# A change to a kernel

A Trainium2 kernel in raw Bass. Each change is traced through the code before it is run; then its result is given, and at the end why.

## The inputs

From the reference program:

~~~python
D_MODEL = 1024
BATCH = 1
SEQ = 128
DEPTH = 2
DEC_BATCH = 1
DEC_SEQ = 512
PAST_LEN = 128
GRID_W = 64
EPS = 1e-6
CONV_W = 512
CONV_K = 3
GLA_HEADS = 4
GLA_DK = 128
GLA_DV = 128
GLA_QK_W = GLA_HEADS * GLA_DK
GLA_W = GLA_HEADS * GLA_DV
GLA_RANK = 16
GLA_TAU = 16.0
GLA_CHUNK = 64
ATT_HEADS = 8
ATT_KV_HEADS = 2
ATT_GROUP = ATT_HEADS // ATT_KV_HEADS
HEAD_DIM = 64
ATT_W = ATT_HEADS * HEAD_DIM
KV_W = ATT_KV_HEADS * HEAD_DIM
WINDOW = 128
BLOCK = 128
ROPE_THETA = 10000.0
N_BRANCH = 3
BRANCH_W = 512
N_EXPERT_GROUPS = 4
EXPERTS_PER_GROUP = 4
N_EXPERTS = N_EXPERT_GROUPS * EXPERTS_PER_GROUP
TOP_K = 2
D_EXPERT = 256
SPLITS = (CONV_W, CONV_W, CONV_W, GLA_QK_W, GLA_QK_W, GLA_W, GLA_W, GLA_RANK, GLA_RANK, ATT_W, KV_W, KV_W, D_MODEL, D_MODEL, D_MODEL)
N_IN = sum(SPLITS)
NEG_INF = -1e30
kernel_name = "hybrid_diffusion_prefix_step"
_drawn_inputs = setup_inputs
def setup_inputs(seed: int = 0) -> dict:
    key = jax.random.key(seed)
    ks = jax.random.split(key, 27)
    D = D_MODEL
    def nrm(i, shape, scale):
        return jax.random.normal(ks[i], shape, jnp.float32) * scale
    return {
        "x_prompt": nrm(0, (BATCH, SEQ, D), 1.0),
        "x_sample": nrm(1, (DEC_BATCH, DEC_SEQ, D), 1.0),
        "state_gla": nrm(2, (DEC_BATCH, DEPTH, 2, GLA_HEADS, GLA_DK, GLA_DV), 0.5),
        "cache_k": nrm(3, (DEC_BATCH, DEPTH, PAST_LEN, ATT_KV_HEADS, HEAD_DIM), 1.0),
        "cache_v": nrm(4, (DEC_BATCH, DEPTH, PAST_LEN, ATT_KV_HEADS, HEAD_DIM), 1.0),
        "c": nrm(5, (DEC_BATCH, D), 1.0),
        "c_ctx": nrm(6, (D,), 1.0),
        "w_ada": nrm(7, (DEPTH, D, 6 * D), 0.5 * D ** -0.5),
        "b_ada": nrm(8, (DEPTH, 6 * D), 0.02),
        "norm1_g": 1.0 + nrm(9, (DEPTH, D), 0.02),
        "norm2_g": 1.0 + nrm(10, (DEPTH, D), 0.02),
        "w_in": nrm(11, (DEPTH, D, N_IN), D ** -0.5),
        "conv_w": nrm(12, (DEPTH, CONV_K, CONV_W), CONV_K ** -0.5),
        "gla_w_gate": nrm(13, (DEPTH, 2, GLA_RANK, GLA_QK_W), GLA_RANK ** -0.5),
        "gla_b_gate": 1.0 + nrm(14, (DEPTH, 2, GLA_QK_W), 0.5),
        "gla_norm_g": 1.0 + nrm(15, (DEPTH, GLA_W), 0.02),
        "attn_sink": nrm(16, (DEPTH, ATT_HEADS), 0.5),
        "w_branch": nrm(17, (DEPTH, N_BRANCH, BRANCH_W, D), BRANCH_W ** -0.5),
        "w_out": nrm(18, (DEPTH, D, D), D ** -0.5),
        "w_route_group": nrm(19, (DEPTH, D, N_EXPERT_GROUPS), D ** -0.5),
        "b_route_group": nrm(20, (DEPTH, N_EXPERT_GROUPS), 0.01),
        "w_route_expert": nrm(21, (DEPTH, D, N_EXPERTS), D ** -0.5),
        "b_route_expert": nrm(22, (DEPTH, N_EXPERTS), 0.01),
        "w_exp_gate": nrm(23, (DEPTH, N_EXPERTS, D, D_EXPERT), D ** -0.5),
        "w_exp_up": nrm(24, (DEPTH, N_EXPERTS, D, D_EXPERT), D ** -0.5),
        "w_exp_down": nrm(25, (DEPTH, N_EXPERTS, D_EXPERT, D), D_EXPERT ** -0.5),
        "final_norm_g": 1.0 + nrm(26, (D,), 0.02),
    }
def setup_inputs(seed=0):
    import zlib
    import numpy as np
    out = dict(_drawn_inputs(seed))
    spreads = {}
    factors = {'state_gla': 8.0,
     'cache_k': 3.459,
     'cache_v': 3.142,
     'norm2_g': 3.519,
     'gla_norm_g': 5.393,
     'attn_sink': 8.0,
     'b_route_group': 8.0,
     'b_route_expert': 8.0,
     'final_norm_g': 2.796}
    for name, (base, spread) in spreads.items():
        noise = np.random.default_rng([zlib.crc32(name.encode()), seed]).standard_normal(out[name].shape)
        drawn = base * np.exp(spread * noise) if base else spread * noise
        out[name] = jnp.asarray(drawn.astype(out[name].dtype))
    for name, factor in factors.items():
        out[name] = (out[name] * factor).astype(out[name].dtype)
    return out
~~~

## The kernel

This version passes the check below. Parts that the changes do not touch are left out, as marked.

~~~python
from contextlib import ExitStack
import numpy as np
import concourse.bass as bass
import concourse.mybir as mybir
F32 = mybir.dt.float32
F32R = mybir.dt.float32r
I32 = mybir.dt.int32
BF16 = mybir.dt.bfloat16
U32 = mybir.dt.uint32
ALU = mybir.AluOpType
ACT = mybir.ActivationFunctionType
AX = mybir.AxisListType
P = 128
DEPTH, D = 2, 1024
KC = D // P
SAMPLE, PROMPT = 512, 128
TOK = SAMPLE + PROMPT
TILES = TOK // P
# ... lines 19 to 37 left out
SPLITS = (CONV_W, CONV_W, CONV_W, HEADS * DK, HEADS * DK, HEADS * DV, HEADS * DV, RANK, RANK, AH * HD, KVH * HD, KVH * HD, D, D, D)
# ... lines 39 to 68 left out
def layer_items(l):
# ... lines 70 to 79 left out
    if l + 1 < DEPTH:
# ... lines 81 to 92 left out
ITEMS = [layer_items(l) for l in range(DEPTH)]
# ... lines 94 to 119 left out
def shape_constants():
# ... lines 121 to 147 left out
    put("tokid", np.stack([np.broadcast_to(r[:, None], (P, TILES)), np.broadcast_to(P * np.arange(TILES), (P, TILES))], -1).reshape(P, 2 * TILES))
# ... lines 149 to 160 left out
def build(nc, a, out_yp, out_ys, out_st, out_ck, out_cv):
    with ExitStack() as ctx:
# ... lines 163 to 171 left out
        def at(name, shape, dt, offset):
            return nc.alloc_sbuf_tensor_at(name, shape, dt, offset=offset)
# ... lines 174 to 179 left out
        ROW = 4 * TOK
        o_ht = room(2 * KC * ROW)
        o_yhi = room(12 * ROW)
        o_ylo = room(12 * ROW)
# ... lines 184 to 193 left out
        sink = own("sink", [P, AH])
        w_rt = own("w_rt", [P, KC, 32])
        b_rt = own("b_rt", [P, NG + NE])
        small = own("small", [P, 88])
        modT = own("modT", [P, 4, 4, 2])
        tri_b = own("tri_b", [P, 2 * P], BF16)
        tok_b = own("tok_b", [P, TILES, 2], BF16)
        info = own("info", [P, 2 * DEPTH + 2], I32)
        assert base[0] <= nc.sbuf_usable_end, (base[0], nc.sbuf_usable_end)
        def C(name):
            c, n = CONST[name]
            return con[:, c:c + n]
        ident, rot, iota, strip = (C(n) for n in ("ident", "rot", "iota", "strip"))
        tri_in = at("tri_in", [P, 2 * P], F32, o_ht)
        crow = at("crow", [2 * KC, P], F32, o_ht + 16 * P)
        eps = C("cst")[:, 0:1]
        one = C("cst")[:, 1:2]
        hT_hi = at("hT_hi", [P, KC, TOK], F32R, o_ht)
        hT_lo = at("hT_lo", [P, KC, TOK], F32R, o_ht + KC * ROW)
        yT_hi = at("yT_hi", [P, 12, TOK], F32R, o_yhi)
        yT_lo = at("yT_lo", [P, 12, TOK], F32R, o_ylo)
        zT_hi = at("zT_hi", [P, KC, TOK], F32R, o_w)
        zT_lo = at("zT_lo", [P, KC, TOK], F32R, o_w + KC * ROW)
        x = at("x", [P, TILES, D], F32, o_yhi)
        gt = at("gt", [P, 2, D], F32, o_yhi + 8 * ROW)
        raw_more = at("raw_more", [P, EXU - RAW, 1024], F32, o_ylo)
        modA = at("modA", [P, 2, D], F32, o_ylo)
        modB = at("modB", [P, 2, D], F32, o_ylo + 8192)
        hbuf = at("hbuf", [P, 2, D], F32, o_ylo + 16384)
        junk = at("junk", [P, D], F32, o_ylo + 24576)
        mrow = at("mrow", [P, 512], F32, o_m + 8192)
        w_more = at("w_more", [P, 2, 1024], F32R, o_m)
        w_v3 = at("w_v3", [P, 2, 1024], F32R, o_w + 32768)
        w_lr = at("w_lr", [P, 2, KC * LRW], F32R, o_w + 21504)
        diag = at("diag", [P, 2, P], F32, o_w + 20480)
        otmp = at("otmp", [P, 2, 512], F32, o_ht + 8192)
        v_sb = at("v_sb", [P, HEADS, TILES, DV], F32, o_w)
        cb = at("cb", [P, 2, TOK], F32, o_w + 4 * ROW)
        En = at("En", [P, 2, TOK], F32, o_w + 6 * ROW)
        asum = at("asum", [P, TILES, P], F32, o_w + 7 * ROW)
        osq = at("osq", [P, TILES, DV], F32, o_w + 6 * ROW)
        tv = at("tv", [P, TILES, P], F32, o_w + 8 * ROW)
        zb = at("zb", [P, 2, TOK], F32, o_w + 9 * ROW)
        sp_ = at("sp_", [P, 2, TOK], F32, o_w + 11 * ROW)
        E_ = at("E_", [P, 2, TOK], F32, o_w + 13 * ROW)
        upad = at("upad", [P, TOK + 4], F32, o_w + 15 * ROW)
        qs = at("qs", [P, TOK], F32, o_yhi + 7 * ROW)
        ks = at("ks", [P, TOK], F32, o_ylo + 7 * ROW)
        NST = SCH + 2
        st = [at("st0", [P, NST, DV], F32, o_yhi + 8 * ROW), at("st1", [P, NST, DV], F32, o_ylo + 8 * ROW)]
        attm = [at("attm0", [P, TILES, P], F32, o_yhi + 10 * ROW), at("attm1", [P, TILES, P], F32, o_ylo + 10 * ROW)]
        rgT = at("rgT", [P, TOK], F32, o_yhi + 11 * ROW)
        yb = at("yb", [P, TILES, DV], F32, o_ylo + 11 * ROW)
        tvT = at("tvT", [P, TOK], F32, o_ylo + 11 * ROW)
        lrT = at("lrT", [LRW, TOK], F32, o_m)
        w_gate = at("w_gate", [LRW, HEADS * DK], F32, o_m + ROW)
        cossin = at("cossin", [P, 2, SAMPLE], F32, o_m)
        cv = at("cv", [P, KVH * HD], F32, o_m + 4608)
        ckd = at("ckd", [P, KVH * HD], F32, o_m + 5120)
        csb = at("csb", [P, TOK], F32, o_m + 5632)
        sgA = at("sgA", [P, TOK], F32, o_m + 5632)
        yf = at("yf", [P, TOK], F32, o_m + 8192)
        scanm = at("scanm", [P, TOK], BF16, o_m + 8192 + ROW)
        rt1 = at("rt1", [P, SAMPLE], F32, o_m + 8192)
        rt2 = at("rt2", [P, SAMPLE], F32, o_m + 10240)
        kout = at("kout", [P, KVH * HD], F32, o_m + 12288)
        s_sb = at("s_sb", [P, 2, TILES, 4 * P], F32, o_w)
        tv_end = o_w + 9 * ROW
        KCOLS = P + TOK
        kT = at("kT", [P, KCOLS], F32, tv_end)
        pT = at("pT", [P, 2, 4 * P], F32, tv_end + KCOLS * 4)
        qT = at("qT", [P, 2, TOK], F32, tv_end + KCOLS * 4 + 4096)
        qraw = at("qraw", [P, TOK], F32, tv_end + KCOLS * 4 + 4096 + 2 * ROW)
        ztA = at("ztA", [P, TOK], F32, tv_end + KCOLS * 4 + 4096 + 3 * ROW)
        assert tv_end + KCOLS * 4 + 4096 + 4 * ROW <= o_w + 16 * ROW
        sg = at("sg", [P, 2, TOK], F32, o_m)
        zacc = at("zacc", [P, TOK], F32, o_m + 2 * ROW)
        zA = at("zA", [P, TOK], F32, o_m + 4 * ROW)
        h2T = at("h2T", [P, 2, KC, P], F32, o_ht)
        lgT = at("lgT", [P, TILES, P], F32, o_ht + 12288)
# ... lines 274 to 280 stand in the diff
        Hq = at("Hq", [P, TILES * NE, 8], BF16, o_ht + 21504)
        Lm = at("Lm", [P, TILES * NE, 16], BF16, o_ht + 22784)
        blk = at("blk", [P, NE, 16], F32, o_ht + 25344)
        vals = at("vals", [P, 1, 16], F32, o_ht + 26368)
        spr = at("spr", [P, 8, 16], F32, o_ht + 26432)
        slot_tab = at("slot_tab", [P, NE * 16 + P + NE], F32, o_m + 4 * ROW)
        block_m, spread_m, expert_m = slot_tab[:, 0:NE * 16], slot_tab[:, NE * 16:NE * 16 + P], slot_tab[:, NE * 16 + P:]
        xT_hi = at("xT_hi", [P, 2, KC, SLOTS], F32R, o_w)
        xT_lo = at("xT_lo", [P, 2, KC, SLOTS], F32R, o_w + 8192)
        hidT_hi = at("hidT_hi", [P, 2, 2, SLOTS], F32R, o_w + 16384)
        hidT_lo = at("hidT_lo", [P, 2, 2, SLOTS], F32R, o_w + 18432)
        hid = at("hid", [P, 2, FE], F32, o_w + 20480)
        hg = at("hg", [P, 2, FE], F32, o_w + 22528)
        yo = at("yo", [P, 2, D], F32, o_w + 24576)
        _rt = [o_m]
        def rt(name, shape, dt=F32):
            o = _rt[0]
            _rt[0] += (4 * int(np.prod(shape[1:])) + 31) // 32 * 32
            assert _rt[0] <= o_m + 3 * ROW
            return at(name, shape, dt, o)
        lgg = rt("lgg", [P, TILES, NG])
        lge = rt("lge", [P, TILES * NG, EPG])
        gmax = rt("gmax", [P, TILES, 1])
        geq = rt("geq", [P, TILES, NG])
        gpk = rt("gpk", [P, TILES, NG])
        goh = rt("goh", [P, TILES, NG])
        gex = rt("gex", [P, TILES, NG])
        gsum = rt("gsum", [P, TILES, 1])
        pgrp = rt("pgrp", [P, TILES, 1])
        lrest = rt("lrest", [P, TILES * NG, EPG])
        eeq = rt("eeq", [P, TILES * NG, EPG])
        epk = rt("epk", [P, TILES * NG, EPG])
        etop = rt("etop", [P, TILES * NG, 1])
        m1 = rt("m1", [P, TILES * NG, 1])
        m2 = rt("m2", [P, TILES * NG, 1])
        oh1 = rt("oh1", [P, TILES * NG, EPG])
        oh2 = rt("oh2", [P, TILES * NG, EPG])
        e21 = rt("e21", [P, TILES, 1])
        wt1 = rt("wt1", [P, TILES, 1])
        wt2 = rt("wt2", [P, TILES, 1])
        E1 = rt("E1", [P, TILES, NE])
        E2 = rt("E2", [P, TILES, NE])
        Em = rt("Em", [P, TILES, NE], BF16)
        rkm = rt("rkm", [P, TILES, NE])
        rpos = rt("rpos", [P, TILES, NE])
        rtmp = rt("rtmp", [P, TILES, NE])
        posf = rt("posf", [P, 2, TILES])
        rsel = rt("rsel", [P, 2, TILES])
        bsel = rt("bsel", [P, 2, TILES])
        rge = rt("rge", [P, 2 * TILES, 4])
        pos = rt("pos", [P, 2, TILES], I32)
        cmax = rt("cmax", [P, 1])
        cge = rt("cge", [P, 4])
        cr = rt("cr", [P, 1])
        crf = rt("crf", [P, 2])
        sidx = rt("sidx", [P, NE], I32)
        stok = rt("stok", [P, EARLY])
        rlo = rt("rlo", [P, TILES * NE, 1])
        rhi = rt("rhi", [P, TILES * NE, 1])
        rint = rt("rint", [P, 2, TILES * NE, 1], I32)
        ss, sd, rstd = small[:, 0:5], small[:, 5:10], small[:, 10:15]
        g_ss, g_ln, g_rs = small[:, 15:20], small[:, 20:25], small[:, 25:30]
        a_mx, a_rd, a_nm, a_rs, a_es = (small[:, 30 + 10 * i:40 + 10 * i] for i in range(5))
        nsink = small[:, 80:88]
        ps = ctx.enter_context(nc.psum_tensor("ps", [P, 8, 512], F32))
        psf = ps[:, :, :].rearrange("p b c -> p (b c)")
        def pair(i, n=TOK, m=P):
            return psf[0:m, 1024 * i:1024 * i + n]
        def two(i, m=P):
            return ps[0:m, 2 * i:2 * i + 2, 0:HT]
        def state_sum(d, n):
            t, q = n // 2, n % 2
            if t == PT:
                return ps[:, 4 + q, d * DV:(d + 1) * DV]
            return ps[:, 2 * d + q, t * DV:(t + 1) * DV]
        def in_two(ap):
            return ap.rearrange("p (a n) -> p a n", a=2)
        mod_d = nc.dram_tensor("mod_scratch", (2, ADA_BLOCKS, D), F32, kind="Internal").ap()
        x_d = nc.dram_tensor("x_scratch", (TOK, D), F32, kind="Internal").ap()
        h2_d = nc.dram_tensor("h2_scratch", (TOK, D), F32, kind="Internal").ap()
        zA_d = nc.dram_tensor("merge_scratch", (KC * P, TOK), F32, kind="Internal").ap()
        ye_d = nc.dram_tensor("expert_scratch", (ROUNDS * NE * SLOTS, D), F32, kind="Internal").ap()
# ... lines 363 to 407 left out
        s_yg = [gather_sem(f"token_rows_loaded{i}") for i in range(TILES)]
# ... lines 409 to 411 left out
        s_fg, s_out, s_sto = sem("final_gain_loaded"), sem("outputs_stored"), sem("states_stored")
# ... lines 413 to 478 left out
        def rounds_before(eng, l):
# ... lines 480 to 482 left out
            return eng.value_load(info[0:1, ds(l * 2, 1)], min_val=1, max_val=5 * DEPTH)
# ... lines 484 to 497 left out
        def _(sp):
# ... lines 499 to 512 left out
            def load_ada(item):
                _, l, b, k = item
                j = SLOT[item]
                sp.dma_start(raw_slot(j), w_ada_u[ds(l * D + k * P, P), b * D:(b + 1) * D]).then_inc(raw_landed(j), 16)
# ... lines 517 to 522 left out
            def load_small(l):
                sp.dma_start(g_norm[:, :], a["gla_norm_g"].rearrange("l (c p) -> p (l c)", p=P)[:, l * HEADS:(l + 1) * HEADS]).then_inc(s_lay2, 16)
                for d in range(2):
                    sp.dma_start(b_gate[:, d, :], a["gla_b_gate"].rearrange("l d (c p) -> p (l d) c", p=P)[
                        :, l * 2 + d, :]).then_inc(s_lay2, 16)
                for j in range(CONV_K):
                    sp.dma_start(conv_w[:, :, j], a["conv_w"].rearrange("l j (c p) -> p (l j) c", p=P)[
                        :, l * CONV_K + j, :]).then_inc(s_lay2, 16)
                sp.dma_start(sink[:, :], a["attn_sink"][ds(l, 1), :].broadcast_to([P, AH])).then_inc(s_lay2, 16)
                sp.dma_start(w_rt[:, :, 0:NG], a["w_route_group"].rearrange("l (k p) n -> p (l k) n", p=P)[
                    :, ds(l * KC, KC), :]).then_inc(s_lay2, 16)
                sp.dma_start(w_rt[:, :, NG:NG + NE], a["w_route_expert"].rearrange("l (k p) n -> p (l k) n", p=P)[
                    :, ds(l * KC, KC), :]).then_inc(s_lay2, 16)
                sp.dma_start(b_rt[:, 0:NG], a["b_route_group"][ds(l, 1), :].broadcast_to([P, NG])).then_inc(s_lay2, 16)
                sp.dma_start(b_rt[:, NG:], a["b_route_expert"][ds(l, 1), :].broadcast_to([P, NE])).then_inc(s_lay2, 16)
            def load_unit(l, u):
                what, i = ORDER[u]
                slot, landed = raw[:, unit_slot(l, u), :], s_raw[unit_slot(l, u)]
                if what in ("v", "out"):
                    j = i % 4
                    dst = slot.rearrange("p (k n) -> p k n", k=2)
                    from_, col = (w_in_u, C_GV) if what == "v" else (w_out_u, 512 * (i // 4))
                    sp.dma_start(dst, from_[:, ds(l * KC + 2 * j, 2), col:col + 512]).then_inc(landed, 16)
                elif what == "lr":
                    dst = slot[:, 0:KC * LRW].rearrange("p (k n) -> p k n", k=KC)
                    sp.dma_start(dst[:, :, 0:2 * RANK], w_in_u[:, ds(l * KC, KC), C_LF:C_LF + 2 * RANK]).then_inc(landed, 16)
                    sp.dma_start(dst[:, :, 2 * RANK:], w_in_u[:, ds(l * KC, KC), C_LB:C_LB + RANK]).then_inc(landed, 16)
                elif what == "Q":
                    dst = slot.rearrange("p (k g n) -> p k g n", k=KC, g=KVH)
                    for g in range(KVH):
                        col = C_TQ + HEAD_OF[KVH * i + g] * HD
                        sp.dma_start(dst[:, :, g, :], w_in_u[:, ds(l * KC, KC), col:col + HD]).then_inc(landed, 16)
                elif what == "yC":
                    for g in range(KVH):
                        dst = raw[HD * g:HD * (g + 1), unit_slot(l, u), 0:4 * P].rearrange("p (k n) -> p k n", k=4)
                        sp.dma_start(dst, w_br_c[:, (l * N_BR + 2) * KVH + g, :, i * P:(i + 1) * P]).then_inc(landed, 16)
                elif what in ("yA", "yB"):
                    dst = slot[:, 0:4 * P].rearrange("p (k n) -> p k n", k=4)
                    b = 0 if what == "yA" else 1
                    sp.dma_start(dst, w_br_u[:, ds(l * 12 + 4 * b, 4), i * P:(i + 1) * P]).then_inc(landed, 16)
                else:
                    col = {"tv": C_TV, "q": C_GQ, "k": C_GK, "r": C_GR, "K": C_TK, "c": C_AC, "h": C_AH, "b": C_AB,
                           "mA": C_MA, "mB": C_MB, "mC": C_MC}[what] + i * P
                    dst = slot.rearrange("p (k n) -> p k n", k=KC)
                    sp.dma_start(dst, w_in_u[:, ds(l * KC, KC), col:col + P]).then_inc(landed, 16)
            for l in range(DEPTH):
                if l:
                    done = rounds_before(sp, l)
                for i, item in enumerate(ITEMS[l]):
                    if BEFORE[item]:
                        wait_free(BEFORE[item])
                    elif l:
                        sp.wait_ge(r_lo, SET + (EXU if i < NEXT_V else RAW) + done * ROUND_UNITS - NEXT_V + i + 1)
                        hold(sp)
                    if l and i == 0:
                        for t in range(TILES):
                            sp.wait_ge(s_yg[t], 32 * l)
                    if l and i == NEXT_V:
                        sp.wait_ge(r_added[0], SET + l)
                    if item[0] == "ada":
                        load_ada(item)
                    elif item[0] == "rows":
                        load_rows(item[1], item[2], raw_slot(SLOT[item]), raw_landed(SLOT[item]))
                    else:
                        load_unit(l, item[2])
                    if l == 0 and i in (1, 2 * KC + 4):
                        for t in (range(2) if i == 1 else range(2, TILES)):
                            src = a["x_sample"][0, t * P:(t + 1) * P, :] if t < PT else a["x_prompt"][0]
                            sp.dma_start(x[:, t, :], src).then_inc(s_x0[int(t >= 2)], 16)
                    if i == (2 * KC + 4 if l == 0 else RAW - 1):
                        load_small(l)
                    if l == 0 and 0 <= i - CLEAR_AT < CLEARS:
                        n = (ROUNDS - 1) * NE * SLOTS // CLEARS
                        sp.dma_start(ye_d[NE * SLOTS + (i - CLEAR_AT) * n:NE * SLOTS + (i - CLEAR_AT + 1) * n, :].rearrange("(b r) d -> b (r d)", r=8),
                                     a["zeros"].rearrange("(o r) n -> o (r n)", o=1).broadcast_to([n // 8, 8 * D])).then_inc(s_clear, 16)
                if l + 1 < DEPTH:
                    sp.wait_ge(s_sd, SET + (l + 1) * 2 * TILES)
                    load_rows(l + 1, 0, junk, s_rows)
                sp.wait_ge(s_info, SET + l + 1)
                done = rounds_before(sp, l)
                now = rounds_now(sp, l)
# ... lines 604 to 609 stand in the diff
                    sp.wait_ge(r_lo, SET + EXU + g)
                    hold(sp)
                    def load(turn, j, e, q):
                        sp.wait_ge(r_lo, SET + g + turn * EXU + j + 1)
                        if isinstance(turn, int) and turn == 0 and RAW <= j < EXU:
                            wait_free(LAST[l][ex_slot(j)])
                        dst, landed = raw_slot(ex_slot(j)), s_rawx[ex_slot(j)]
                        if q < 4:
                            c = (l * NE + e) * (KC // 2) + q
                            for i, w_ in enumerate((w_eg_u, w_eu_u)):
                                sp.dma_start(dst[:, 512 * i:512 * i + 512].rearrange("p (o n) -> p o n", o=1), w_[:, ds(c, 1), :]).then_inc(landed, 16)
                        else:
                            c = (l * NE + e) * 2 + q - 4
                            sp.dma_start(dst, w_ed_u[ds(c * P, P), :]).then_inc(landed, 16)
                            sp.sem_inc(landed, 16)
                    def prologue():
                        for q in range(4):
                            load(0, q, 0, q)
                    def step(turn, i, first=False, last=False):
                        e = turn * 2 + i
                        for j, q in in_order(i):
                            load(turn, j, e if q < 4 else e - 1, q)
                    def epilogue():
                        for q in (4, 5):
                            load(NE // 2 - 1, 6 + q, NE - 1, q)
                        for j in range(NEXT_V):
                            sp.wait_ge(r_lo, SET + g + NE // 2 * EXU + RAW + j + 1)
                            if l + 1 < DEPTH:
                                for kk in range(2):
                                    sp.dma_start(raw[:, j, 512 * kk:512 * kk + 512].rearrange("p (k n) -> p k n", k=1),
                                                 w_in_u[:, ds((l + 1) * KC + 2 * j + kk, 1), C_GV:C_GV + 512]).then_inc(s_rawx[j], 16)
                            else:
# ... lines 642 to 650 stand in the diff
                sp.dma_start(dst, x[:, t, :]).then_inc(s_out, 16)
            sp.wait_ge(s_out, SET + 16 * (TILES + 2 * DEPTH))
            sp.wait_ge(s_sto, SET + 16 * 2 * HEADS * DEPTH)
        @block.gpsimd
        def _(pool):
            set_semaphores(pool, 1)
            nc.gpsimd.memset(w_rt[:, :, NG + NE:], 0.0)
            pool.drain()
            nc.gpsimd.memset(info[:, :], 0).then_inc(s_init, 1)
            def split(l, u):
                slot, hi, lo = unit_slot(l, u), hi_of(ring_of(u)), lo_of(ring_of(u))
                n = u_cols(u)
                pool.wait_ge(s_raw[slot], unit_landed(l, u))
                if ring_of(u) == SPL:
                    pool.wait_ge(s_z, SET + (l + 1) * KC)
                elif u > 4:
                    pool.wait_ge(s_used, SET + l * UNITS + ring_before(u) + 1)
                nc.gpsimd.tensor_copy(hi[:, 0:n], raw[:, slot, 0:n])
                pool.drain()
                nc.gpsimd.tensor_tensor(lo[:, 0:n], raw[:, slot, 0:n], hi[:, 0:n].bitcast(F32),
                                        ALU.subtract).then_inc(s_split, 1)
            for l in range(DEPTH):
                if l:
                    before = rounds_before(pool, l)
                    pool.wait_ge(r_used, SET + EX_SPL + before * ROUND_UNITS)
                    hold(pool)
                    pool.sem_inc(s_split, NEXT_V)
                for u in range(NEXT_V if l else 0, UNITS):
                    split(l, u)
                pool.wait_ge(s_info, SET + l + 1)
                done = rounds_before(pool, l)
                now = rounds_now(pool, l)
                for i in range(2):
                    pool.wait_ge(s_h2s[i], SET + 16 * tiles_of(i) * (l + 1))
                hold(pool)
                with pool.Fori(0, now) as r:
                    g = done + r
                    pool.wait_ge(r_slots, SET + 3 * g + 1)
                    for e in range(NE):
                        if e == EARLY:
                            pool.wait_ge(r_slots, SET + 3 * g + 2)
                        if e >= 2:
                            pool.wait_ge(r_T, SET + g * NE + e - 1)
                        else:
                            pool.wait_ge(r_T, SET + g * NE)
                        hold(pool)
                        nc.gpsimd.indirect_dma_start(
                            out=xg[:, e % 2, :], out_offset=None, in_=h2_d,
                            in_offset=bass.IndirectOffsetOnAxis(ap=sidx[:, e:e + 1].bitcast(U32), axis=0)).then_inc(r_xg[e % 2], 16)
                after = rounds_before(pool, l + 1)
                pool.wait_ge(r_slots, SET + after * 3)
                for i in range(2):
                    pool.wait_ge(r_ys[i], SET + after * (16 * NE // 2))
                for t in range(TILES):
                    for k in range(2):
                        hold(pool)
                        nc.gpsimd.indirect_dma_start(
                            out=yg[t][:, k, :], out_offset=None, in_=ye_d,
                            in_offset=bass.IndirectOffsetOnAxis(ap=pos[:, k, t:t + 1].bitcast(U32), axis=0)).then_inc(s_yg[t], 16)
        @block.scalar
        def _(act):
            set_semaphores(act, 2)
            A = nc.scalar.activation
            xs = a["x_sample"].rearrange("b (t p) d -> p (b t) d", p=P)
            act.wait_ge(s_c0, SET + 32)
            A(crow[:, :], crow[:, :], ACT.Silu).then_inc(s_cond, 1)
            act.wait_ge(s_const, SET + 32)
            def root(t, done_):
                act.drain()
                A(junk[:, :], x[:, t, :], ACT.Square, accum_out=ss[:, t:t + 1])
                act.drain()
                A(sd[:, t:t + 1], ss[:, t:t + 1], ACT.Sqrt, bias=eps, scale=1.0 / D).then_inc(done_, 1)
            def weigh_first(l, t):
                act.wait_ge(s_yg[t], 32 * l)
                A(yg[t][:, 0, :], yg[t][:, 0, :], ACT.Copy, scale=wt1[:, t, :]).then_inc(r_first, 1)
            def store_mod(l, p):
                act.wait_ge(s_mrow, SET + l * ADA_PAIRS + p + 1)
                rows_ = mod_d.rearrange("g b (c n) -> g (b c) n", c=2)
                for g in range(2):
                    act.dma_start(rows_[g, 4 * p:4 * p + 4, :], mrow[g:P:32, :]).then_inc(s_mst, 16)
            def load_mod(dst, b, loaded):
                for g in range(2):
                    act.dma_start(dst[:, g, :], mod_d[g:g + 1, b, :].broadcast_to([P, D])).then_inc(loaded, 16)
            act.drain()
            A(g_ln[:, 0:1], eps, ACT.Sqrt)
            for l in range(DEPTH):
# ... lines 737 to 1006 left out
                with act.Fori(0, now) as r:
# ... lines 1008 to 1044 left out
                    def epilogue():
                        result(NE // 2 - 1, 0)
                        result(NE // 2 - 1, 1)
                        for j in range(NEXT_V):
                            if l + 1 < DEPTH:
# ... lines 1050 to 1052 left out
                        if l + 1 == DEPTH:
# ... lines 1054 to 1057 left out
            for t in range(2):
                weigh_first(DEPTH, t)
            for t in range(TILES):
                act.wait_ge(r_added[t], SET + DEPTH)
                root(t, s_sd)
                if t + 2 < TILES:
                    weigh_first(DEPTH, t + 2)
        @block.vector
        def _(dve):
# ... lines 1067 to 1077 left out
            def sum_rows(l, t):
                dve.wait_ge(s_yg[t], 32 * l)
# ... lines 1080 to 1096 left out
            for l in range(DEPTH):
# ... lines 1098 to 1189 left out
                def decayed(h):
                    hh = l * HEADS + h
                    for d in range(2):
# ... lines 1193 to 1198 left out
                        ev = E_[:, d, :].rearrange("p (n c) -> p n c", c=CHUNK)[:, :, last:last + 1].broadcast_to([P, NCH, CHUNK])
                        V.tensor_tensor(sp_[:, d, :].rearrange("p (n c) -> p n c", c=CHUNK), En[:, d, :].rearrange("p (n c) -> p n c", c=CHUNK),
                                        ev, ALU.mult).then_inc(s_gin, 1)
                def masked_scores(h):
                    hh = l * HEADS + h
                    for d in range(2):
                        dve.wait_ge(s_gatt, SET + hh * 2 + d + 1)
                        for o in (0, CHUNK):
                            c = slice(o, o + CHUNK)
                            m = C(("fwd", "bwd")[d])[c, :].bitcast(I32).rearrange("p (o c) -> p o c", o=1).broadcast_to([CHUNK, TILES, CHUNK])
# ... lines 1209 to 1405 left out
                def bc(ap, n):
                    return ap.broadcast_to([P, ap.shape[1], n])
# ... lines 1408 to 1410 left out
                def per_row(ap, rows_):
                    return ap.rearrange("p (o n) -> p o n", o=1).broadcast_to([P, rows_, ap.shape[1]])
# ... lines 1413 to 1448 left out
                for k, Ek in enumerate((E1, E2)):
                    V.tensor_tensor((rtmp, rpos)[k][:, :, :], C("base").rearrange("p (o e) -> p o e", o=1).broadcast_to([P, TILES, NE]), Ek[:, :, :], ALU.mult)
# ... lines 1451 to 1467 left out
                V.tensor_tensor(cge[:, :], cmax[:, :].broadcast_to([P, 4]), C("thr"), ALU.is_gt)
# ... lines 1469 to 1488 left out
                with dve.Fori(0, now) as r:
# ... lines 1490 to 1496 left out
                    def own_blocks():
# ... lines 1498 to 1502 left out
                        V.tensor_tensor(spr[:, :, :], vals[:, :, :].broadcast_to([P, 8, 16]), spread_m.rearrange("p (h n) -> p h n", h=8), ALU.mult).then_inc(r_oh, 1)
# ... lines 1504 to 1506 left out
                    for e in range(EARLY):
                        V.tensor_tensor(onehot[:, e, :, :], iota.rearrange("p (o s) -> p o s", o=1).broadcast_to([P, TILES, SLOTS]),
                                        rkm[:, :, e:e + 1].broadcast_to([P, TILES, SLOTS]), ALU.is_equal).then_inc(r_oh, 1)
# ... lines 1510 to 1517 left out
                    V.tensor_tensor(Hm[:, :, :], iota[:, 0:P:16].rearrange("p (o h) -> p o h", o=1).broadcast_to([P, TILES * NE, 8]),
                                    rhi[:, :, :].broadcast_to([P, TILES * NE, 8]), ALU.is_equal)
                    V.tensor_tensor(Lm[:, :, :], iota[:, 0:16].rearrange("p (o n) -> p o n", o=1).broadcast_to([P, TILES * NE, 16]),
                                    rlo[:, :, :].broadcast_to([P, TILES * NE, 16]), ALU.is_equal)
                    dve.drain()
                    V.tensor_scalar(Hp[:, :, :], Hm[:, :, :], C("tokid")[:, 0:1], None, ALU.mult)
                    V.tensor_tensor(Hq[:, :, :].rearrange("p (t e) h -> p t (e h)", t=TILES), Hm[:, :, :].rearrange("p (t e) h -> p t (e h)", t=TILES),
                                    C("tokid").rearrange("p (t i) -> p t i", i=2)[:, :, 1:2].broadcast_to([P, TILES, P]), ALU.mult).then_inc(r_oh, 1)
                    def positions():
                        V.tensor_scalar(rkm[:, :, :], rkm[:, :, :], -float(SLOTS), None, ALU.add)
                        V.tensor_tensor(rge[:, :, :], rsel[:, :, :].rearrange("p k (t o) -> p (k t) o", o=1).broadcast_to([P, 2 * TILES, 4]),
# ... lines 1529 to 1581 left out
                    def epilogue():
                        turned_hidden(NE // 2 - 1, 1)
                        for j in range(NEXT_V):
                            if l + 1 < DEPTH:
                                dve.wait_ge(r_hi, SET + g * ROUND_UNITS + NE // 2 * EXU + j + 1)
                                V.tensor_tensor(lo_of(ring_of(j)), raw_slot(j), hi_of(ring_of(j)).bitcast(F32), ALU.subtract).then_inc(r_lo, 1)
                        if l + 1 == DEPTH:
# ... lines 1589 to 1592 left out
            sum_rows(DEPTH, 0)
            gate_rows(DEPTH, 0)
            add_experts(DEPTH, 0)
            for t in range(TILES):
                more = t + 1 < TILES
                if more:
                    sum_rows(DEPTH, t + 1)
                dve.wait_ge(s_sd, SET + DEPTH * 2 * TILES + t + 1)
                V.reciprocal(rstd[:, t:t + 1], sd[:, t:t + 1])
                if more:
                    gate_rows(DEPTH, t + 1)
                dve.drain()
                if t == 0:
                    dve.wait_ge(s_fg, SET + 16)
                V.scalar_tensor_tensor(x[:, t, :], x[:, t, :], rstd[:, t:t + 1], fgain[:, :], ALU.mult, ALU.mult).then_inc(s_fy, 1)
                if more:
                    add_experts(DEPTH, t + 1)
        @block.tensor
        def _(pe):
# ... lines 1612 to 1660 left out
            for l in range(DEPTH):
# ... lines 1662 to 1988 left out
                for t in range(TILES):
# ... lines 1990 to 1992 left out
                    if t >= 3:
                        route(t - 3)
                        if l + 1 < DEPTH:
                            ada_quad(l + 1, 0, t - 3)
                def first_quads(k0, k1):
                    if l + 1 < DEPTH:
# ... lines 1999 to 2091 left out
_INS = ["x_prompt", "x_sample", "state_gla", "cache_k", "cache_v", "c", "c_ctx", "w_ada", "b_ada", "norm1_g", "norm2_g",
        "w_in", "conv_w", "gla_w_gate", "gla_b_gate", "gla_norm_g", "attn_sink", "w_branch", "w_out", "w_route_group",
        "b_route_group", "w_route_expert", "b_route_expert", "w_exp_gate", "w_exp_up", "w_exp_down", "final_norm_g"]
_OUTS = [("y_prompt", (1, PROMPT, D)), ("y_sample", (1, SAMPLE, D)), ("new_state_gla", (1, DEPTH, 2, HEADS, DK, DV)),
         ("new_cache_k", (1, DEPTH, PROMPT, KVH, HD)), ("new_cache_v", (1, DEPTH, PROMPT, KVH, HD))]
# ... lines 2097 to 2108 left out
~~~

## The check

Each version is built for the chip and then run in the instruction-level simulator with its race detector on. The run must end, and the outputs must be finite and agree with the reference within bounds. A version can fail by a data race, a semaphore race, a deadlock, NaN or inf, wrong values, a read of memory that it has not written, or a refusal by the build. The simulator fills memory that was never written with NaN and refuses most reads of bytes that still belong to an earlier tile. The race detector takes semaphore waits and drains, with what follows from them, as order. Queue order serves between TensorE's matmuls and transposes, except in the row-tile case below; on another engine it does not order a compute instruction's write after an earlier compute instruction's read, whatever the distance. It also counts as data races, when nothing orders them, two engines on one PSUM bank and 32-partition quadrant, reads included; two matmuls from different row tiles of one tiling mode into one bank and quadrant; and two Pool instructions in which different Q7 cores both read or both write the same 16 partitions, the cores being counted from each operand's start partition. A wait on an engine's compute instruction covers its earlier compute instructions. Most reads of SBUF or PSUM bytes last written under another tensor's name are refused, padding included.

## Change 1, to the kernel above

~~~diff
--- before.py
+++ after.py
@@ -274,7 +274,7 @@
         xg = at("xg", [P, 2, D], F32, o_ht + 8192)
         yg = [raw[:, 4:6, :], at("yg1", [P, 2, D], F32, o_ylo), at("yg2", [P, 2, D], F32, o_ylo + 8192),
               at("yg3", [P, 2, D], F32, o_w + 12288), at("yg4", [P, 2, D], F32, o_w + 24576)]
-        fgain = at("fgain", [P, D], F32, o_ylo + 16384)
+        fgain = at("fgain", [P, D], F32, o_ylo + 24576)
         onehot = at("onehot", [P, EARLY, TILES, SLOTS], BF16, o_ht + 16384)
         Hm = at("Hm", [P, TILES * NE, 8], BF16, o_ht + 18944)
         Hp = at("Hp", [P, TILES * NE, 8], BF16, o_ht + 20224)
@@ -604,6 +604,8 @@
                 for i in range(2):
                     sp.wait_ge(s_h2s[i], SET + 16 * tiles_of(i) * (l + 1))
                 sp.wait_ge(s_hps, SET + (l + 1) * 2 * TILES)
+                if l + 1 == DEPTH:
+                    sp.dma_start(fgain[:, :], a["final_norm_g"].rearrange("(o d) -> o d", o=1).broadcast_to([P, D])).then_inc(s_fg, 16)
                 hold(sp)
                 with sp.Fori(0, now) as r:
                     g = (done + r) * ROUND_UNITS
@@ -642,9 +644,6 @@
                                 hold(sp)
                                 sp.sem_inc(s_rawx[j], 32)
                     expert_steps(sp, prologue, step, epilogue)
-            for t in range(TILES):
-                sp.wait_ge(s_yg[t], 32 * DEPTH)
-            sp.dma_start(fgain[:, :], a["final_norm_g"].rearrange("(o d) -> o d", o=1).broadcast_to([P, D])).then_inc(s_fg, 16)
             for t in range(TILES):
                 sp.wait_ge(s_fy, SET + t + 1)
                 dst = out_ys[0, t * P:(t + 1) * P, :] if t < PT else out_yp[0]
~~~

### Trace

1. The hunks in order.
 - Hunk 1: `fgain`, `[P, D]` F32 (4096 bytes a partition), moves from `o_ylo + 16384` to `o_ylo + 24576`.
 - Hunk 2: in layer 1 only (`l + 1 == DEPTH`), SP issues the gain DMA after its `s_h2s` and `s_hps` waits and before the round loop. It adds 16 to `s_fg`.
 - Hunk 3: the five `s_yg[t]` waits at 64 (32 * DEPTH) and the late gain DMA go away. The output stores follow directly.

2. Space and operands. `ROW` is 4 * 640 = 2560, so `o_ylo` has 12 * 2560 = 30720 bytes. The new `fgain` covers 24576 to 28672 and stays inside. The DMA goes from DRAM to SBUF with the same broadcast source as before, and its shapes are unchanged. No bounds or legality fault follows.

3. Some of the tensors sharing `o_ylo`, in offsets from it:
 - `modA` is 0 to 8192, `modB` 8192 to 16384, `hbuf` 16384 to 24576.
 - `yg1` is 0 to 8192 and `yg2` 8192 to 16384.
 - `st1` starts at 20480, `attm1` at 25600, `yb` and `tvT` at 28160.
 - `junk = at("junk", [P, D], F32, o_ylo + 24576)` is 24576 to 28672, exactly the new `fgain`.

4. Can the expert weights overwrite the early gain? The epilogue calls `load(NE // 2 - 1, 6 + q, ...)` with q = 4 and 5, so the last unit is 11, which fits `EXU` = 12. `yg[0]` is `raw[:, 4:6, :]`, so `RAW` is at least 6. `raw_more` then has at most 6 rows of 4096 bytes and ends by 24576. It stops where `fgain` starts, so this suspicion closes on the shape of `raw_more`. The old address at 16384 would not have been safe in the rounds if `RAW` were 6.

5. Can the new DMA meet earlier tenants? The GLA and attention tensors of layer 1 overlap it, and so does `junk` in that layer's normalisation. SP first passes `s_h2s[i]` at `16 * tiles_of(i) * 2` and `s_hps` at 2 * 2 * 5 = 20. The increments of `s_hps` and most of that code are left out, so nothing is charged to this place. `load_rows(l + 1, 0, junk, s_rows)` runs only for l = 0, so it does not write there in layer 1.

6. Semaphores. `s_fg` gets 16 once, at l = 1, and DVE waits for `SET + 16` at t = 0, so the count agrees. The new DMA waits on nothing that depends on `s_fg`. The removed `s_yg` waits protected the old early bytes and delayed only the gain load. ACT (`weigh_first`) and DVE (`sum_rows`) keep their own `s_yg` waits, and the stores still wait for `s_fy` at `SET + t + 1`. No hang appears.

7. Is `junk` dead after the new load? The ACT tail runs `act.wait_ge(r_added[t], SET + DEPTH)`, then `root(t, s_sd)`. `root` contains `A(junk[:, :], x[:, t, :], ACT.Square, accum_out=ss[:, t:t + 1])`. For t = 0, 1, 2, 3, 4 it writes all 4096 bytes of the gain row. `junk` is live through the whole tail.

8. What orders the gain DMA before the first of those writes? The printed wait on its completion is DVE's `dve.wait_ge(s_fg, SET + 16)` at t = 0. DVE reaches it only after `s_sd` at `SET + 20 + 1`, and that increment comes from ACT's `root(0)`. The `junk` write at t = 0 therefore precedes the `s_fg` wait. `r_added[0]` comes from DVE's `add_experts(DEPTH, 0)`, before that wait. The weight DMAs later on SP's queue carry other semaphores. The Trainium skill's DMA page states that completion is not FIFO per issuing engine and that the completion semaphore gives the order. The printed chain leaves the DMA write and the ACT write unordered.

9. The readers. DVE at t = 0 passes `s_sd` = `SET + 21` and `s_fg`, then reads `fgain[:, :]` in `scalar_tensor_tensor`. ACT goes on to `root(1)` once `r_added[1]` reaches `SET + 2`. The last printed call, `add_experts(DEPTH, 1)`, follows the t = 0 gain read in program order. Whether that holds the t = 1 write back depends on where `r_added` is incremented, in lines left out. This read-write pair is not needed for the finding.

10. The values. Even with the rounds long enough for the DMA to land early, `root(0)` replaces the gain with squares of x. DVE's t = 0 read then meets bytes last written under `junk`, a refused read that would otherwise give wrong outputs. It comes later than the conflict of step 8.

11. Ranking. The unordered pair (gain DMA write, ACT `junk` write at t = 0) is met first, and the read under the wrong name follows in DVE's first output tile. The move clears the expert weights but lands on the Square scratch. The forecast is a data race, with the refused read as the nearest alternative.

Verdict before the run: it fails with a data race (chance of passing: 2 in 100).

### Result

The version read memory that it had not written, or went out of bounds.

~~~text
RuntimeError: Attempt to read data for sbuf tensor fgain_133 (id: 90) accessed memory that's potentially conflicting with
  - junk_79 (line 173, 
~~~

## Trying a fix

Step 10 found it: `fgain_133` is the gain row DVE reads, `junk_79` is the Square scratch `root(0)` writes at the same `o_ylo + 24576`; the message is cut after line 173, the `at` helper. The repair needs bytes untouched from the early load through the tail, such as `o_ht + 28672`.

~~~diff
--- before.py
+++ after.py
@@ -275,5 +275,5 @@
         yg = [raw[:, 4:6, :], at("yg1", [P, 2, D], F32, o_ylo), at("yg2", [P, 2, D], F32, o_ylo + 8192),
               at("yg3", [P, 2, D], F32, o_w + 12288), at("yg4", [P, 2, D], F32, o_w + 24576)]
-        fgain = at("fgain", [P, D], F32, o_ylo + 24576)
+        fgain = at("fgain", [P, D], F32, o_ht + 28672)
         onehot = at("onehot", [P, EARLY, TILES, SLOTS], BF16, o_ht + 16384)
         Hm = at("Hm", [P, TILES * NE, 8], BF16, o_ht + 18944)
~~~

The row takes `o_ht` bytes 28672 to 32768 of 40960, above `spr`, which ends at 26944, so neither `junk` nor the round tables touch it. Only `hT_lo` shares these bytes; layer 1's projections likely finish with it before the `s_h2s` and `s_hps` waits pass. The early load and the count 16 of `s_fg` stay. The risk is a left-out reader of `hT_lo`, or an order that those waits do not carry, which seems small. Chance of passing: 90 in 100.

The patched version passed the check.

The pass confirms that the row at `o_ht + 28672` survives from the early load to its reads; the patched version was not run on a chip. The patch cures the fault, adds no wait and gives up no part of the change. The try guessed, with "likely", when the projections finish with `hT_lo`, since those lines are left out; the pass bears it out. That only `hT_lo` shares these bytes was likewise judged from the printed placements alone. No other printed place needs mending.

## Why change 1 failed

The rule is the check's: most reads of bytes last written under another tensor's name are refused, this one included. Before the change `fgain` lay at 16384 to 20480 of `o_ylo`, outside the Square scratch, and was loaded only after the `s_yg` waits. A chip would be harmed by the code's own order (not run): with the gain landed before `root(0)`, DVE would multiply by squares of x.

The trace in hindsight. Steps 7 and 10 had the cause. Steps 8 and 11 ranked a race ahead of it, and the run reported no race. Step 8 took "completion is not FIFO per issuing engine" as closing the matter.

The same DMA page says that a semaphore increment lands only after every earlier write from that SDMA engine, across its queues; its counterexample is a later k = 1 DMA behind a k = 16 one. Here the gain load spans 128 partitions, and the later expert loads into `dst[:, 512 * i:512 * i + 512]` likely also use 16 engines. The round's compute consumes them before `root(0)`, so their full counts likely cover the gain write. That should have been traced before calling the pair unordered. Whether the detector counts this order is not shown by the message.

Step 10's refused read needs only that the gain landed before `root(0)` wrote `junk`, as the refusal shows it did in this run. Given that, `s_sd` puts the `junk` write before DVE's read. Step 4's `EXU` = 12 was inferred from j = 11, not printed. The patched version no longer uses that area for the gain, so its pass does not test that closing.

To carry over. When a buffer is moved and its load made earlier, list every tensor on the new bytes that is written between load and last read, scratch outputs such as `junk` included. Before calling a DMA unordered, check whether later DMAs of the same queue on all the same SDMA engines, awaited to their full counts, already cover it.
